# Filler transposes on the tensor engine at stalls in the GLA, KV, attention and router phases

A Trainium2 kernel in raw Bass, reviewed for correctness before it was run.

## The reference

~~~python
import jax, jax.numpy as jnp
from jax import lax
import numpy as np
D_MODEL = 1024
BATCH = 1
SEQ = 256
DEPTH = 2
DEC_BATCH = 8
DEC_SEQ = 1
PAST_LEN = 256
PAGE_SIZE = 128
N_A_LAYERS = DEPTH // 2
N_B_LAYERS = DEPTH - N_A_LAYERS
N_DENSE = (DEPTH + 1) // 2
N_MOE = DEPTH // 2
GLA_HEADS = 4
GLA_KEY_DIM = D_MODEL // 2
GLA_VAL_DIM = D_MODEL
GLA_DK = GLA_KEY_DIM // GLA_HEADS
GLA_DV = GLA_VAL_DIM // GLA_HEADS
GLA_GATE_RANK = 16
GLA_GATE_NORM = 16.0
GLA_CHUNK = 64
GLA_IN_DIM = 2 * GLA_KEY_DIM + 2 * GLA_VAL_DIM + GLA_GATE_RANK
SB_HEADS = 16
SB_HEAD_DIM = D_MODEL // SB_HEADS
SB_QBLOCK = 128
SB_BIAS_INIT = -7.0
D_FF = 2816
N_EXPERTS = 8
TOP_K = 2
D_FF_EXPERT = 3584
EPS = 1e-6
kernel_name = "yoco_gla_stickbreaking_adaln_decoder_step"
def rmsnorm(x, g):
    xf = x.astype(jnp.float32)
    y = xf * lax.rsqrt(jnp.mean(xf * xf, axis=-1, keepdims=True) + EPS)
    return (y * g.astype(jnp.float32)).astype(x.dtype)
def modulate(h, shift, scale):
    return h * (1 + scale[:, None, :]) + shift[:, None, :]
def gla_scan(q, k, v, log_a, s0):
    B, L = q.shape[:2]
    C = min(GLA_CHUNK, L)
    n = -(-L // C)
    pad = n * C - L
    def prep(t):
        t = jnp.pad(t.astype(jnp.float32), ((0, 0), (0, pad), (0, 0), (0, 0)))
        return t.reshape(B, n, C, t.shape[2], t.shape[3]).swapaxes(0, 1)
    qc, kc, vc, ac = prep(q), prep(k), prep(v), prep(log_a)
    causal = jnp.tril(jnp.ones((C, C), dtype=bool))[None, :, :, None, None]
    def step(S, inp):
        qi, ki, vi, ai = inp
        b = jnp.cumsum(ai, axis=1)
        o_inter = jnp.einsum('bthk,bhkv->bthv', qi * jnp.exp(b), S)
        diff = b[:, :, None] - b[:, None, :]
        decay = jnp.exp(jnp.where(causal, diff, -jnp.inf))
        scores = jnp.einsum('bthk,bshk,btshk->bhts', qi, ki, decay)
        o_intra = jnp.einsum('bhts,bshv->bthv', scores, vi)
        b_last = b[:, -1]
        S = jnp.exp(b_last)[..., None] * S + jnp.einsum('bshk,bshv->bhkv', ki * jnp.exp(b_last[:, None] - b), vi)
        return S, o_inter + o_intra
    S, o = lax.scan(step, s0.astype(jnp.float32), (qc, kc, vc, ac))
    o = o.swapaxes(0, 1).reshape(B, n * C, o.shape[3], o.shape[4])[:, :L]
    return o, S
def gla_mixer(h, s0, w_in, w_gate2, b_gate, g_norm, w_out):
    B, L, _ = h.shape
    proj = h @ w_in
    q, k, v, g, r = jnp.split(proj, [GLA_KEY_DIM, 2 * GLA_KEY_DIM, 2 * GLA_KEY_DIM + GLA_VAL_DIM,
                                     2 * GLA_KEY_DIM + 2 * GLA_VAL_DIM], axis=-1)
    log_a = jax.nn.log_sigmoid((r @ w_gate2 + b_gate).astype(jnp.float32)) / GLA_GATE_NORM
    q = q.reshape(B, L, GLA_HEADS, GLA_DK) * (GLA_DK ** -0.5)
    k = k.reshape(B, L, GLA_HEADS, GLA_DK)
    v = v.reshape(B, L, GLA_HEADS, GLA_DV)
    o, S = gla_scan(q, k, v, log_a.reshape(B, L, GLA_HEADS, GLA_DK), s0)
    o = rmsnorm(o, g_norm).reshape(B, L, GLA_VAL_DIM).astype(h.dtype) * jax.nn.silu(g)
    return o @ w_out, S
def stick_breaking_attention(q, k, v, bias, q_offset):
    Lq = q.shape[1]
    bias_f = bias.astype(jnp.float32)[None, :, None, None]
    outs = []
    for start in range(0, Lq, SB_QBLOCK):
        stop = min(start + SB_QBLOCK, Lq)
        n_keys = q_offset + stop - 1
        qb = q[:, start:stop].astype(jnp.float32)
        kb = k[:, :n_keys].astype(jnp.float32)
        vb = v[:, :n_keys].astype(jnp.float32)
        z = jnp.einsum('bqhd,bkhd->bhqk', qb, kb) * (SB_HEAD_DIM ** -0.5) + bias_f
        t_pos = q_offset + jnp.arange(start, stop)
        s_pos = jnp.arange(n_keys)
        mask = s_pos[None, :] < t_pos[:, None]
        log1m = jnp.where(mask, jax.nn.log_sigmoid(-z), 0.0)
        later = lax.cumsum(log1m, axis=3, reverse=True) - log1m
        log_att = jnp.where(mask, log1m + z + later, -jnp.inf)
        outs.append(jnp.einsum('bhqk,bkhd->bqhd', jnp.exp(log_att), vb))
    return jnp.concatenate(outs, axis=1).astype(q.dtype)
def sb_mixer(h, k_all, v_all, q_offset, w_q, b_sb, w_out):
    B, L, _ = h.shape
    q = (h @ w_q).reshape(B, L, SB_HEADS, SB_HEAD_DIM)
    o = stick_breaking_attention(q, k_all, v_all, b_sb, q_offset)
    return o.reshape(B, L, D_MODEL) @ w_out
def shared_kv(x, c, kv_norm, kv_ada_w, kv_ada_b, kv_w):
    B, L, _ = x.shape
    shift, scale = jnp.split(jax.nn.silu(c) @ kv_ada_w + kv_ada_b, 2, axis=-1)
    h = modulate(rmsnorm(x, kv_norm), shift, scale)
    k, v = jnp.split(h @ kv_w, 2, axis=-1)
    return k.reshape(B, L, SB_HEADS, SB_HEAD_DIM), v.reshape(B, L, SB_HEADS, SB_HEAD_DIM)
def swiglu(h, w_gate_up, w_down):
    a, b = jnp.split(h @ w_gate_up, 2, axis=-1)
    return (jax.nn.silu(a) * b) @ w_down
def moe_swiglu(h, w_router, b_router, w_gate_up, w_down):
    logits = (h @ w_router).astype(jnp.float32) + b_router.astype(jnp.float32)
    top_val, top_idx = lax.top_k(logits, TOP_K)
    top_w = jax.nn.softmax(top_val, axis=-1)
    gates = jnp.sum(jax.nn.one_hot(top_idx, N_EXPERTS, dtype=jnp.float32) * top_w[..., None], axis=-2)
    gates = gates.astype(h.dtype)
    y = jnp.zeros_like(h)
    for e in range(N_EXPERTS):
        y = y + gates[..., e:e + 1] * swiglu(h, w_gate_up[e], w_down[e])
    return y
def trunk(x, c, gla_s0, past_k, past_v, p):
    q_offset = past_k.shape[1]
    new_states = []
    k_all = v_all = new_k = new_v = None
    for layer in range(DEPTH):
        sh1, sc1, g1, sh2, sc2, g2 = jnp.split(jax.nn.silu(c) @ p['ada_w'][layer] + p['ada_b'][layer], 6, axis=-1)
        h = modulate(rmsnorm(x, p['norm_mix'][layer]), sh1, sc1)
        if layer < N_A_LAYERS:
            out, S = gla_mixer(h, gla_s0[layer], p['gla_w_in'][layer], p['gla_w_gate2'][layer],
                               p['gla_b_gate'][layer], p['gla_norm'][layer], p['gla_w_out'][layer])
            new_states.append(S)
        else:
            bi = layer - N_A_LAYERS
            out = sb_mixer(h, k_all, v_all, q_offset, p['sb_w_q'][bi], p['sb_b'][bi], p['sb_w_out'][bi])
        x = x + g1[:, None, :] * out
        h = modulate(rmsnorm(x, p['norm_ffn'][layer]), sh2, sc2)
        if layer % 2 == 0:
            f = swiglu(h, p['ffn_w_gate_up'][layer // 2], p['ffn_w_down'][layer // 2])
        else:
            f = moe_swiglu(h, p['moe_w_router'][layer // 2], p['moe_b_router'][layer // 2],
                           p['moe_w_gate_up'][layer // 2], p['moe_w_down'][layer // 2])
        x = x + g2[:, None, :] * f
        if layer == N_A_LAYERS - 1:
            new_k, new_v = shared_kv(x, c, p['kv_norm'], p['kv_ada_w'], p['kv_ada_b'], p['kv_w'])
            k_all = jnp.concatenate([past_k.astype(new_k.dtype), new_k], axis=1)
            v_all = jnp.concatenate([past_v.astype(new_v.dtype), new_v], axis=1)
    shf, scf = jnp.split(jax.nn.silu(c) @ p['final_ada_w'] + p['final_ada_b'], 2, axis=-1)
    y = modulate(rmsnorm(x, p['final_norm']), shf, scf)
    return y, new_k, new_v, jnp.stack(new_states)
def setup_inputs(seed: int = 0) -> dict:
    key = jax.random.key(seed)
    ks = iter(jax.random.split(key, 40))
    def nrm(shape, scale):
        return jax.random.normal(next(ks), shape, jnp.float32) * scale
    def gain(shape):
        return 1.0 + nrm(shape, 0.02)
    n_pages = PAST_LEN // PAGE_SIZE
    n_pool = (DEC_BATCH * n_pages * 5) // 4
    d = D_MODEL
    out = {}
    out['x_prompt'] = nrm((BATCH, SEQ, d), 1.0)
    out['x_sample'] = nrm((DEC_BATCH, DEC_SEQ, d), 1.0)
    out['cache_k'] = nrm((n_pool, PAGE_SIZE, SB_HEADS, SB_HEAD_DIM), 1.0)
    out['cache_v'] = nrm((n_pool, PAGE_SIZE, SB_HEADS, SB_HEAD_DIM), 1.0)
    out['state_gla'] = nrm((N_A_LAYERS, DEC_BATCH, GLA_HEADS, GLA_DK, GLA_DV), 0.5)
    out['page_table'] = jax.random.permutation(next(ks), n_pool)[:DEC_BATCH * n_pages].reshape(
        DEC_BATCH, n_pages).astype(jnp.int32)
    out['c_prompt'] = nrm((BATCH, d), 1.0)
    out['c_sample'] = nrm((DEC_BATCH, d), 1.0)
    out['ada_w'] = nrm((DEPTH, d, 6 * d), 0.5 * d ** -0.5)
    out['ada_b'] = nrm((DEPTH, 6 * d), 0.02)
    out['norm_mix'] = gain((DEPTH, d))
    out['norm_ffn'] = gain((DEPTH, d))
    out['gla_w_in'] = nrm((N_A_LAYERS, d, GLA_IN_DIM), d ** -0.5)
    out['gla_w_gate2'] = nrm((N_A_LAYERS, GLA_GATE_RANK, GLA_KEY_DIM), GLA_GATE_RANK ** -0.5)
    out['gla_b_gate'] = nrm((N_A_LAYERS, GLA_KEY_DIM), 0.02)
    out['gla_norm'] = gain((N_A_LAYERS, GLA_DV))
    out['gla_w_out'] = nrm((N_A_LAYERS, GLA_VAL_DIM, d), GLA_VAL_DIM ** -0.5)
    out['kv_norm'] = gain((d,))
    out['kv_ada_w'] = nrm((d, 2 * d), 0.5 * d ** -0.5)
    out['kv_ada_b'] = nrm((2 * d,), 0.02)
    out['kv_w'] = nrm((d, 2 * d), d ** -0.5)
    out['sb_w_q'] = nrm((N_B_LAYERS, d, d), d ** -0.5)
    out['sb_b'] = SB_BIAS_INIT + nrm((N_B_LAYERS, SB_HEADS), 0.1)
    out['sb_w_out'] = nrm((N_B_LAYERS, d, d), d ** -0.5)
    out['ffn_w_gate_up'] = nrm((N_DENSE, d, 2 * D_FF), d ** -0.5)
    out['ffn_w_down'] = nrm((N_DENSE, D_FF, d), D_FF ** -0.5)
    out['moe_w_router'] = nrm((N_MOE, d, N_EXPERTS), d ** -0.5)
    out['moe_b_router'] = nrm((N_MOE, N_EXPERTS), 0.01)
    out['moe_w_gate_up'] = nrm((N_MOE, N_EXPERTS, d, 2 * D_FF_EXPERT), d ** -0.5)
    out['moe_w_down'] = nrm((N_MOE, N_EXPERTS, D_FF_EXPERT, d), D_FF_EXPERT ** -0.5)
    out['final_norm'] = gain((d,))
    out['final_ada_w'] = nrm((d, 2 * d), 0.5 * d ** -0.5)
    out['final_ada_b'] = nrm((2 * d,), 0.02)
    return out
def reference(x_prompt, x_sample, cache_k, cache_v, state_gla, page_table, c_prompt, c_sample,
              ada_w, ada_b, norm_mix, norm_ffn, gla_w_in, gla_w_gate2, gla_b_gate, gla_norm, gla_w_out,
              kv_norm, kv_ada_w, kv_ada_b, kv_w, sb_w_q, sb_b, sb_w_out, ffn_w_gate_up, ffn_w_down,
              moe_w_router, moe_b_router, moe_w_gate_up, moe_w_down, final_norm, final_ada_w, final_ada_b):
    p = dict(ada_w=ada_w, ada_b=ada_b, norm_mix=norm_mix, norm_ffn=norm_ffn, gla_w_in=gla_w_in,
             gla_w_gate2=gla_w_gate2, gla_b_gate=gla_b_gate, gla_norm=gla_norm, gla_w_out=gla_w_out,
             kv_norm=kv_norm, kv_ada_w=kv_ada_w, kv_ada_b=kv_ada_b, kv_w=kv_w, sb_w_q=sb_w_q, sb_b=sb_b,
             sb_w_out=sb_w_out, ffn_w_gate_up=ffn_w_gate_up, ffn_w_down=ffn_w_down,
             moe_w_router=moe_w_router, moe_b_router=moe_b_router, moe_w_gate_up=moe_w_gate_up,
             moe_w_down=moe_w_down, final_norm=final_norm, final_ada_w=final_ada_w, final_ada_b=final_ada_b)
    b_p = x_prompt.shape[0]
    gla0 = jnp.zeros((N_A_LAYERS, b_p, GLA_HEADS, GLA_DK, GLA_DV), jnp.float32)
    empty = jnp.zeros((b_p, 0, SB_HEADS, SB_HEAD_DIM), x_prompt.dtype)
    y_prompt, k_prompt, v_prompt, gla_prompt = trunk(x_prompt, c_prompt, gla0, empty, empty, p)
    b_s = x_sample.shape[0]
    past_k = cache_k[page_table].reshape(b_s, -1, SB_HEADS, SB_HEAD_DIM)
    past_v = cache_v[page_table].reshape(b_s, -1, SB_HEADS, SB_HEAD_DIM)
    y_sample, k_sample, v_sample, gla_sample = trunk(x_sample, c_sample, state_gla, past_k, past_v, p)
    return (y_prompt, y_sample, k_prompt, v_prompt, gla_prompt, k_sample, v_sample, gla_sample)
_drawn_inputs = setup_inputs
def setup_inputs(seed=0):
    import zlib
    import numpy as np
    out = dict(_drawn_inputs(seed))
    spreads = {}
    factors = {'cache_k': 6.302,
     'cache_v': 5.417,
     'gla_b_gate': 6.442,
     'gla_norm': 8.0,
     'kv_norm': 8.224,
     'sb_w_q': 4.09,
     'sb_b': 8.0,
     'moe_b_router': 23.035,
     'final_norm': 7.846,
     'norm_ffn': 4.913,
     'kv_ada_b': 2.898,
     'final_ada_b': 2.672}
    for name, (base, spread) in spreads.items():
        noise = np.random.default_rng([zlib.crc32(name.encode()), seed]).standard_normal(out[name].shape)
        drawn = base * np.exp(spread * noise) if base else spread * noise
        out[name] = __import__('jax').numpy.asarray(drawn.astype(out[name].dtype))
    for name, factor in factors.items():
        out[name] = (out[name] * factor).astype(out[name].dtype)
    return out
~~~

## The kernel before

This version passed the check below.

Parts that the change does not touch are left out, as marked.

~~~python
from contextlib import ExitStack
import concourse.bass as bass
from concourse import mybir
ALU = mybir.AluOpType
ACT = mybir.ActivationFunctionType
AX = mybir.AxisListType
F32 = mybir.dt.float32
F32R = mybir.dt.float32r
U32 = mybir.dt.uint32
I32 = mybir.dt.int32
P = 128
D = 1024
KC = D // P
TP = 256
NB = 8
T = TP + NB
TT = 3
TOK = [P, P, NB]
NC9 = 1 + NB
STRIP = 32
STRIPS = P // STRIP
GH, DK, DV, C = 4, 128, 256, 64
NCH = TP // C
HALF = C // 2
GR = 16
SH, SD = 16, 64
PAGES = 2
FF, FE, NE = 2816, 3584, 8
FFC, FEC = FF // P, FE // P
DOWN_ROWS = -(-FFC // KC)
EPS = 1e-6
EXP_CAP = 43.0
S0 = 4
S_UNITS = (2, 3)
RING = 3
UNITS = 4
QUART = 1024
AHEAD = UNITS - 1
CAP = 96
ROUNDS = 3
OUT = D // (ROUNDS + 1)
E_RING = 6
TILE = 4096
MIX0, FFN0, MIX1, KV, FFN1, FINAL = range(6)
IN_GLA, IN_GLA_OUT, IN_FFN, IN_Q, IN_KV, IN_SB_OUT = range(6)
IN_OF = {MIX0: IN_GLA, FFN0: IN_FFN, MIX1: IN_Q, KV: IN_KV}
SHORT, SHORT_IN = list(IN_OF), list(IN_OF.values())
LONG_NO = {MIX0: 0, FFN1: 1, FINAL: 2}
ROOT_NO = {MIX0: 0, FFN0: 1, MIX1: 2, FFN1: 3, FINAL: 4}
SHIFT = {MIX0: 0, FFN0: 24, KV: 96, MIX1: 48, FFN1: 72, FINAL: 112}
SCALE = {MIX0: 8, FFN0: 32, KV: 104, MIX1: 56, FFN1: 80, FINAL: 120}
GAIN = {MIX0: 0, FFN0: 16, KV: 32, MIX1: 8, FFN1: 24, FINAL: 40}
GATE = {MIX0: 16, FFN0: 40, MIX1: 64, FFN1: 88}
GLA_GAIN, GLA_BIAS, VEC_B = 48, 50, 54
ADA_ORDER = [0, 2, 1, 3, *range(4, 16), *range(24, 28), *range(16, 24), *range(28, 32)]
ADA_GROUPS = ((0, (0, 1)), (4, (2, 3)), (10, (4, 5)), (22, (6, 7)), (28, (2, 3)), (30, (0, 1)))
BESIDE_STATES = {1: 8, 3: 9}
BEHIND_SUMS = {FFN0: (10, 11), MIX1: (20, 21), KV: ()}
BESIDE_UP = {2: 12, 3: 13, 4: 14, 5: 15, 6: 16, 7: 17, 8: 18, 9: 19}
ADA_STARTS = [start for start, _ in ADA_GROUPS]
ADA_BANKS = [[banks for start, banks in ADA_GROUPS if start <= i][-1][i % 2] for i in range(len(ADA_ORDER))]
ADA_NEEDED = {MIX0: 4, FFN0: 10, MIX1: 16, KV: 20, FFN1: 26, FINAL: 32}
STREAM = ([("ada", i) for i in range(4)] + [("gla_in", i) for i in range(6)] + [("ada", i) for i in range(4, 10)]
# ... lines 64 to 70 left out
TILE_AT = {k: n for n, k in enumerate(STREAM)}
STAYS = {("ffn_up", 1): ("ada", 10), ("sb_q", 1): ("ada", 20)}
SLOT_AT, BEFORE = [], []
# ... lines 74 to 76 left out
BASE = SLOT_AT[-1] + 1
OLD_SLOTS = [(BASE + j) % RING for j in range(RING)]
LAST_IN = [max(n for n, s in enumerate(SLOT_AT) if s == slot) for slot in OLD_SLOTS]
HALVES = ((0, 512), (2048, 384))
HALF_TILES = 4
UP_TILES = 4 * HALF_TILES
DOWN_CHUNKS = (4, 4, 4, 4, 3, 3, 3, 3)
PER_E = UP_TILES + len(DOWN_CHUNKS)
CHUNKS = ((0, 8), (8, 8), (16, 12))
TURN_AT = {9: 0, 11: 1, 17: 2}
ROWS_TURN_AT = 21
EARLY_AT = 19
WORK = 13 * 1024 + 96
WORK3 = WORK - 3 * P - SH
SPLIT = [t for t in STREAM if t[0] not in ("k_cache", "v_cache", "ada")]
UNIT_AT = {t: 4 * n for n, t in enumerate(SPLIT)}
LATE = [UNIT_AT[kind, 0] + m for kind in ("gla_in", "gla_out", "sb_out") for m in range(AHEAD)]
NU = 4 * len(SPLIT)
BLOCKS = ([("gla_in", i) for i in range(24)] + [("gla_out", i) for i in range(8)] + [("ffn_up", i) for i in range(44)]
          + [("ffn_down", i) for i in range(8)] + [("sb_q", i) for i in range(8)] + [("kv", i) for i in range(16)]
          + [("sb_out", i) for i in range(8)])
BLOCK_AT = {k: n for n, k in enumerate(BLOCKS)}
BY_ACT = ("gla_in", "kv", "sb_q")
NEVER = -1.0e30
ELSEWHERE = 1000.0
Q_ROWS = 3
PAGES_DURING = {4: (0, 0), 5: (0, 1), 6: (1, 0), 7: (1, 1), 9: (0, 2), 10: (0, 3), 11: (1, 2), 12: (1, 3), 14: (0, 4), 15: (0, 5)}
PAGES_AFTER = (((1, 4), (1, 5)), ((0, 6), (0, 7), (1, 6), (1, 7)))
ADA_DURING = {0: 22, 1: 23, 3: 24, 4: 25, 6: 26, 7: 27}
OWN_DURING = {2: 0, 3: 1, 5: 2, 6: 3}
TURNS = [(t, q) for q in range(4) for t in range(TT)]
TURN_AFTER = {5: 0, 6: 1, 7: 2, 9: 3, 10: 4, 11: 5, 13: 6, 14: 7, 15: 8}
def build(nc, A, O, cap=CAP):
    y_prompt, y_sample, k_prompt, v_prompt, gla_prompt, k_sample, v_sample, gla_sample = O
    ctx = ExitStack()
    with ctx:
        def sb(name, shape, dt=F32):
            return ctx.enter_context(nc.sbuf_tensor(name, shape, dt))
        def sem(name):
            return ctx.enter_context(nc.semaphore(name))
# ... lines 117 to 120 left out
        s_hi, s_lo = [[stage.enter_context(nc.sbuf_tensor(f"s_{part}{i}", [P, GH, DV], F32)) for i in range(UNITS)]
# ... lines 122 to 124 left out
        e_ring = [stage.enter_context(nc.sbuf_tensor(f"e_ring{i}", [P, TILE], F32)) for i in range(2)]
# ... lines 126 to 152 left out
        psum = ctx.enter_context(nc.psum_tensor("psum", [P, 8 * 512], F32))
        pb = [psum[:, i * 512:(i + 1) * 512] for i in range(8)]
        stages = ctx.enter_context(ExitStack())
        def st_sb(stage, name, shape, dt=F32):
            return stage.enter_context(nc.sbuf_tensor(name, shape, dt))
# ... lines 158 to 238 left out
        q_scratch = nc.dram_tensor("q_scratch", [NB, D], F32)[:]
        h_rows = nc.dram_tensor("h_rows", [T, D], F32)[:]
        expert_out = nc.dram_tensor("expert_out", [(NE - 1) * CAP, D], F32)[:]
        expert_gated = nc.dram_tensor("expert_gated", [(NE - 1) * CAP, D], F32)[:]
        last_rows = nc.dram_tensor("last_rows", [3, D], F32)[:]
# ... lines 244 to 307 left out
        S = {}
# ... lines 309 to 311 left out
        named("consts", "c_zero", "small_loaded", "c_loaded", "x_loaded", "vec_turned", "vec_kept",
# ... lines 313 to 321 left out
              "os_done", "state_stored", "act_ready", "act_hi_ready", "kv_turned",
              "kv_kept", "kv_stored", "qs_turned", "qs_kept", "q_stored", *(f"q_row{i}_loaded" for i in range(Q_ROWS)),
              "att_consts", "bias_ready", "z_s_ready",
              "prod0_ready", "prod1_ready", "z_done", "soft_ready",
# ... lines 326 to 479 left out
        def _(eng):
# ... lines 481 to 543 left out
            for g in range(STRIPS):
# ... lines 545 to 549 left out
                eng.memset(sel_own[lo:lo + STRIP, at0:at0 + 1], 1.0).then_inc(S["att_consts"], 1)
            eng.wait_ge(S["qs_kept"], 1)
            eng.dma_start(q_scratch, qs_tok).then_inc(S["q_stored"], 16)
            eng.wait_ge(S["q_stored"], 16)
# ... lines 554 to 606 left out
                    eng.wait_ge(S["y_e_sent"], 64 * (e + 1))
                    eng.nop().then_inc(S["y_kept_free"], 1)
                for t in range(TT):
                    if t == 2:
                        eng.wait_ge(S["x_final"], 1)
                    for c in range(2):
                        eng.indirect_dma_start(back[t][0:TOK[t], c, :], None, expert_gated if t < 2 else expert_out,
                                               row_index(row_back, t, c)).then_inc(S[f"y_back{t}"], 16)
            with eng.Else():
                for t in range(TT):
                    eng.wait_ge(S["y_kept"], 2 * t + 2)
                    dst_y = (y_prompt[0, t * P:(t + 1) * P, :] if t < 2 else y_sample.rearrange("b s d -> (b s) d"))
                    eng.dma_start(dst_y, ytok[0:TOK[t], t, :]).then_inc(S["y_stored"], 16)
            for b in range(NB):
                eng.wait_ge(S[f"s0_moved{b}"], 32)
            eng.wait_ge(S["state_stored"], 16)
            eng.wait_ge(S["kv_stored"], 16 * 6)
            eng.wait_ge(S["y_stored"], 16 * TT)
        @block.tensor
        def _(eng):
            eng.wait_ge(S["consts"], 11 + STRIPS)
            eng.wait_ge(S["c_silu"], 1)
            for k in range(KC):
                last = eng.transpose(pb[5][:, k * 16:k * 16 + NC9], csilu[:, k * P:(k + 1) * P], ident[0:NC9, 0:NC9])
            last.then_inc(S["c_turned"], 1)
            eng.wait_ge(S["x_loaded"], 16 * TT)
            for k in range(KC):
                if k >= 2:
                    eng.wait_ge(S["x_kept"], k - 1)
                for t in range(TT):
                    n = TOK[t]
                    last = eng.transpose(pb[6 + k % 2][:, t * P:t * P + n], xtok[0:n, t, k * P:(k + 1) * P], ident[0:n, 0:n])
                last.then_inc(S["x_turned"], 1)
            def has_unit(n):
                eng.wait_ge(S["lo_ready"], n + 1)
            def ada_turn(i):
                eng.wait_ge(S["ada_copied"], i + 1)
                for j in range(4):
                    last = eng.transpose(pb[ADA_BANKS[i]][:, j * P:(j + 1) * P], ada_row[:, i % 2, j * P:(j + 1) * P], ident[:])
                last.then_inc(S["ada_turned"], 1)
            def ada_strips(i, half):
                for g in range(STRIPS):
                    k = half * STRIPS + g
                    last = eng.matmul(pb[ADA_BANKS[i]][g * STRIP:(g + 1) * STRIP, :], c_pad[:, k, :],
                                      cols8(slot("ada", i))[:, k, :], start=half == 0, stop=half == 1)
                    if half == 1:
                        last.then_inc(S["ada_done"], 1)
            def ada_whole(i):
                landed(eng, "ada", i)
                ada_strips(i, 0)
                ada_strips(i, 1)
            def ada_behind(m):
                eng.wait_ge(S["ada_kept"], BEHIND_SUMS[m][0])
                for i in BEHIND_SUMS[m]:
                    ada_whole(i)
            def turn_behind(m, i):
                if i < len(BEHIND_SUMS[m]):
                    ada_turn(BEHIND_SUMS[m][i])
            def ada(lo, hi, ends=False):
                for u in range(lo, hi):
                    i, j = u // 4, u % 4
                    if j == 0 and i >= 1 and i in ADA_STARTS:
                        eng.wait_ge(S["ada_kept"], i)
                    elif j == 0 and i >= 2:
                        eng.wait_ge(S["ada_kept"], i - 1)
                    if j == 1:
                        landed(eng, "ada", i)
                    if j % 2 == 1:
                        ada_strips(i, j // 2)
                    if j == 1 and i not in ADA_STARTS:
                        ada_turn(i - 1)
# ... lines 678 to 813 left out
                        eng.wait_ge(S["outer_done"], STRIPS * b + g - 1)
                    last = eng.matmul(pb[g % 2][:, g // 2 * DV:(g // 2 + 1) * DV], k_rows[rows_g, b, :],
                                      rows_kv[rows_g, P:3 * P], start=True, stop=True)
                    last.then_inc(S["outer_done"], 1)
            def outputs_s(b):
                eng.wait_ge(S["s_updated"], b + 1)
                if b == 0:
                    eng.wait_ge(S["q_pad_ready"], 1)
                    eng.wait_ge(S["o_scaled"], 1)
                for g in range(GH):
                    last = eng.matmul(pb[4][g * STRIP:(g + 1) * STRIP, 0:DV], q_pad[:, g, b * STRIP:(b + 1) * STRIP],
                                      s0[b][:, g, :], start=b == 0, stop=b == NB - 1, skip_group_check=True)
                    last.then_inc(S["os_done"], 1)
            def turn_o(t):
                eng.wait_ge(S["o_scaled"], 2)
                if t == 1:
                    eng.wait_ge(S["o_gated"], 2)
                for k in range(KC):
                    last = eng.transpose(pb[6 + k % 2][:, k // 2 * P:(k // 2 + 1) * P], o_tok[:, t, k * P:(k + 1) * P], ident[:])
                last.then_inc(S["o_turned"], 1)
            AFTER_IN = {17: (turn_v, 0), 18: (scores_o,), 20: (turn_v, 1), 21: (turn_kv_s,), 22: (updates, 0), 23: (updates, 1)}
            project("gla_in", 6, IN_GLA, first=1, then=lambda i: i in AFTER_IN and AFTER_IN[i][0](*AFTER_IN[i][1:]))
            eng.wait_ge(S["kept_act"], 24)
            ada(16, 20)
            updates(2)
            ada(20, 24)
            updates(3)
            outer(0)
            outputs(0)
            ada(24, 28)
            outputs(1)
            outer(1)
            ada(28, 32)
            for b in range(NB):
                outputs_s(b)
                if b + 2 < NB:
                    outer(b + 2)
                if b in (3, 5):
                    turn_o(b // 4)
                if b in BESIDE_STATES:
                    ada(4 * BESIDE_STATES[b], 4 * BESIDE_STATES[b] + 4)
            ada_turn(9)
            eng.wait_ge(S["os_scaled"], 1)
            for a in range(2):
                last = eng.transpose(pb[5][:, a * P:(a + 1) * P], o_s[:, a * P:(a + 1) * P], ident[:])
            last.then_inc(S["os_turned"], 1)
            eng.wait_ge(S["ada_kept"], 10)
            project("gla_out", 2, IN_GLA_OUT)
            sum_squares(FFN0)
            ada_behind(FFN0)
            def behind_up(i):
                turn_behind(FFN0, i)
                if i % 4 == 0 and i // 4 in BESIDE_UP:
                    ada_turn(BESIDE_UP[i // 4])
            for i in range(11):
                if i in BESIDE_UP:
                    eng.wait_ge(S["ada_kept"], BESIDE_UP[i])
                    ada_whole(BESIDE_UP[i])
                project("ffn_up", i + 1, IN_FFN, first=i, then=behind_up)
            for i in range(2 * DOWN_ROWS):
                half, r = i // DOWN_ROWS, i % DOWN_ROWS
                ks = chunks_of("ffn_down", i)
                for j in range(4):
                    n, u = BLOCK_AT["ffn_down", 4 * half + j], UNIT_AT["ffn_down", i] + j
                    has_unit(u)
                    if r == 0:
                        free_bank(n)
                    wh, wl = unit(w_hi, "ffn_down", u, ks), unit(w_lo, "ffn_down", u, ks)
                    for k in range(ks):
                        f = KC * r + k
                        if half == 0 and j == 0:
                            eng.wait_ge(S["act_ready"], f + 1)
                        last = three(pb[n % 4][:, 0:T], wh[:, k, :], wl[:, k, :], act_hi[:, f, :], act_lo[:, f, :],
                                     f == 0, f == FFC - 1)
                    last.then_inc(S["unit_used"], 1)
            sum_squares(MIX1)
            ada_behind(MIX1)
            project("sb_q", 2, IN_Q, then=lambda i: turn_behind(MIX1, i))
            def turn_kv(i):
                t, q = TURNS[i]
                n = TOK[t]
                eng.wait_ge(S["kept_act"], empt[BLOCK_AT["kv", 4 * q + 3]][1])
                if i >= 2:
                    eng.wait_ge(S["kv_kept"], i - 1)
                for j in range(4):
                    last = eng.transpose(pb[6 + i % 2][0:n, j * P:(j + 1) * P], kvq[:, 4 * q + j, t * P:t * P + n], ident[:])
                last.then_inc(S["kv_turned"], 1)
            eng.wait_ge(S["kept_act"], empt[BLOCK_AT["sb_q", 7]][1])
            eng.wait_ge(S["ada_kept"], 22)
            for j in range(8):
                last = eng.transpose(pb[4 + j // 4][0:NB, (j % 4) * P:(j % 4 + 1) * P], kvq[:, 16 + j, TP:T], ident[:])
            last.then_inc(S["qs_turned"], 1)
            def behind_kv(i):
                if i in TURN_AFTER:
                    if TURN_AFTER[i] == 0:
                        eng.wait_ge(S["ada_kept"], 22)
                    turn_kv(TURN_AFTER[i])
            project("kv", 4, IN_KV, then=behind_kv)
            def z_products(g):
                if g >= 2:
                    eng.wait_ge(S["p_exp"], g - 1)
                to = [pb[2 * (g % 2) + a] for a in range(2)]
                heads = [slice(a * SD, (a + 1) * SD) for a in range(2)]
                for a in range(2):
                    eng.matmul(to[a][:, 0:384], sixty_fourth[:], bias_r[:, 2 * g + a:2 * g + a + 1].to_broadcast([P, 384]),
                               start=True, stop=False, skip_group_check=True)
                for a in range(2):
                    eng.matmul(to[a][:, 0:256].rearrange("p (s t) -> p s t", s=2), ident_r[:],
                               never[:].unsqueeze(1).to_broadcast([P, 2, P]), start=False, stop=False, skip_group_check=True)
                for n, (s, t) in enumerate(((0, 0), (1, 1), (0, 1))):
                    for a in range(2):
                        last = eng.matmul(to[a][:, n * P:(n + 1) * P], kvq[heads[a], g, s * P:(s + 1) * P],
                                          kvq[heads[a], 16 + g, t * P:(t + 1) * P], start=False, stop=True,
                                          skip_group_check=True)
                last.then_inc(S["z_done"], 1)
            def later_sums(g):
                eng.wait_ge(S["l_ready"], g + 1)
                lg = l_buf[:, g % 2, :, :]
                for a in range(2):
                    eng.matmul(pb[2 * (g % 2) + a][:, 0:384], neg_after[:], lg[:, a, :], start=False, stop=False,
                               skip_group_check=True)
                for a in range(2):
                    last = eng.matmul(pb[2 * (g % 2) + a][:, 256:384], neg_ones[:], lg[:, a, P:2 * P], start=False, stop=True,
                                      skip_group_check=True)
                last.then_inc(S["rc_done"], 1)
            def values(g):
                eng.wait_ge(S["p_exp"], g + 1)
                eng.wait_ge(S["hl_ready"], IN_SB_OUT * KC + g)
                pg = p_buf[:, g % 2, :, :]
                to = [pb[4][a * SD:(a + 1) * SD, 0:TP] for a in range(2)]
                v = [slice(D + (2 * g + a) * SD, D + (2 * g + a + 1) * SD) for a in range(2)]
                for n, (s, t) in enumerate(((0, 0), (0, 1), (1, 1))):
                    for a in range(2):
# ... lines 947 to 966 left out
                for j in range(4):
                    last = eng.matmul(rows_s.rearrange("p (a j) b -> p a j b", a=2)[:, :, j, 2 * i:2 * i + 2],
                                      own_v.rearrange("p h d -> p (h d)")[:, j * P:(j + 1) * P],
                                      sel_own.rearrange("p (a o) -> p a o", a=2), start=True, stop=True, skip_group_check=True)
                last.then_inc(S["os_done_all"], 1)
            eng.wait_ge(S["kept_act"], empt[BLOCK_AT["kv", 15]][1])
            eng.wait_ge(S["att_consts"], 4 + 2 * STRIPS)
            eng.wait_ge(S["bias_ready"], 2)
            G = SH // 2
            z_products(0)
            z_products(1)
            for i in range(9, 12):
                turn_kv(i)
            for g in range(G + 1):
                if g < G:
                    later_sums(g)
                if g in OWN_DURING and OWN_DURING[g] >= 1:
                    own_rows(OWN_DURING[g] - 1, g - 1)
                if g == 0:
                    eng.wait_ge(S["kv_kept"], 12)
                    eng.wait_ge(S["qs_kept"], 1)
                if g >= 1:
                    values(g - 1)
                if g in ADA_DURING:
                    ada(4 * ADA_DURING[g], 4 * ADA_DURING[g] + 4, ends=g == G - 1)
                if g + 2 < G:
                    z_products(g + 2)
                if g == 1:
                    eng.wait_ge(S["l_s"], 1)
                    neg = pb[5][:, 0:P].rearrange("p (b h) -> p b h", b=NB), pb[5][:, P:2 * P].rearrange("p (b h) -> p b h", b=NB)
                    eng.matmul(neg[0], neg_after[:], ls[:, 0, :, :], start=True, stop=False, skip_group_check=True)
                    eng.matmul(neg[0], neg_ones[:], ls[:, 1, :, :], start=False, stop=True, skip_group_check=True)
                    eng.matmul(neg[1], neg_after[:], ls[:, 1, :, :], start=True, stop=True, skip_group_check=True).then_inc(S["rcs_done"], 1)
                if g in OWN_DURING:
                    values_s(OWN_DURING[g])
            own_rows(NB // 2 - 1, G)
            eng.wait_ge(S["os_lo"], 1)
            project("sb_out", 2, IN_SB_OUT)
            sum_squares(FFN1)
            eng.wait_ge(S["kept_dve"], empt[-1][1])
            eng.wait_ge(S["ada_kept"], 28)
            ada_whole(28)
            ada_whole(29)
            def turn_h(i):
                t, a = i // 2, i % 2
                if i >= 2:
                    eng.wait_ge(S["h_tok_kept"], i - 1)
                for j in range(4):
                    last = eng.transpose(pb[6 + i % 2][0:TOK[t], j * P:(j + 1) * P], h[:, 4 * a + j, t * P:t * P + TOK[t]], ident[:])
                last.then_inc(S["h_tok_turned"], 1)
            eng.wait_ge(S["hs_ready"], FFN1 + 1)
            for k in range(KC):
                eng.wait_ge(S["h_ready"], LONG_NO[FFN1] * KC + k + 1)
                last = eng.matmul(pb[4][0:NE, 0:T], w_router[:, k, :], h[:, k, :], start=k == 0, stop=k == KC - 1)
            last.then_inc(S["logits_done"], 1)
            ada_turn(28)
            ada_turn(29)
            eng.wait_ge(S["lg_kept"], 1)
            for t in range(TT):
                last = eng.transpose(pb[5][0:TOK[t], t * NE:(t + 1) * NE], lg8[:, t * P:t * P + TOK[t]], ident[0:NE, 0:NE])
            last.then_inc(S["lg_turned"], 1)
            for i in range(2 * TT):
                turn_h(i)
            eng.wait_ge(S["gates_ready"], 1)
            for t in range(TT):
                n = TOK[t]
                to = pb[5][0:n, t * NE:(t + 1) * NE]
                eng.matmul(to, before[0:n, 0:n], chosen[0:n, t, :], start=True, stop=t == 0)
                for s in range(t):
                    eng.matmul(to, ones[:, 0:n], chosen[:, s, :], start=False, stop=s == t - 1)
            for t in range(TT):
                n = TOK[t]
                last = eng.matmul(pb[5][:, TT * NE:(TT + 1) * NE], ones[0:n, :], chosen[0:n, t, :], start=t == 0, stop=t == 2)
            last.then_inc(S["count_done"], 1)
            ada_whole(30)
            def find(e, bank):
                for t in range(TT):
                    last = eng.matmul(bank[0:CAP, 2 * e:2 * e + 2], picks[0:TOK[t], e * TT + t, :], token_r[0:TOK[t], t, :],
                                      start=t == 0, stop=t == TT - 1)
                return last
            eng.wait_ge(S["rows_placed"], 1)
            find(0, pb[4]).then_inc(S["rows_found"], 1)
            ada_whole(31)
            ada_turn(30)
            for lo, hi, value in ((1, 4, 3), (4, NE, 4)):
                eng.wait_ge(S["rows_placed"], value)
                for e in range(lo, hi):
                    last = find(e, pb[3])
            last.then_inc(S["rows_found"], 1)
            ada_turn(31)
            eng.wait_ge(S["most_ready"], 1)
            busiest = eng.value_load(most[0:1, 0:1], min_val=0, max_val=T)
            with eng.If(busiest <= cap):
                eng.wait_ge(S["last_gains"], 1)
                for n, row in enumerate((mod[:, GATE[FFN1]:GATE[FFN1] + KC, 0], gain[:, FINAL, :, 0],
                                         mod[:, SHIFT[FINAL]:SHIFT[FINAL] + KC, 0])):
                    last = eng.transpose(pb[2][0:KC, n * P:(n + 1) * P], row, ident[:])
                last.then_inc(S["once_turned"], 1)
                def turn_rows(bank0):
                    for a in range(2):
                        for k in range(4):
                            last = eng.transpose(pb[bank0 + a][:, k * CAP:(k + 1) * CAP], xe_rows[:, (4 * a + k) * P:(4 * a + k + 1) * P],
                                                 ident[0:CAP, 0:CAP])
                        last.then_inc(S["xe_turned"], 1)
                def turn(part):
                    lo, n = CHUNKS[part]
                    bank0 = 0 if part == 2 else 6
                    base, width = HALVES[lo // 16]
                    for c in range(lo, lo + n):
                        r, at0 = divmod(c * P - base, width)
                        to = pb[bank0 + (c - lo) // 4][:, (c - lo) % 4 * CAP:((c - lo) % 4 + 1) * CAP]
                        if r < ROUNDS:
                            last = eng.transpose(to, act_e[0:CAP, r * width + at0:r * width + at0 + P], ident[0:CAP, 0:CAP])
                            continue
                        for s in range(ROUNDS):
                            last = eng.transpose(to[:, s * STRIP:(s + 1) * STRIP], act_e[CAP:P, s * width + at0:s * width + at0 + P],
                                                 ident[CAP:P, CAP:P])
                    last.then_inc(S["turned"], 1)
                def rounds(outs, tokens, j, k, width, first, stop, opens=(0, 1, 2)):
                    for r in range(ROUNDS):
                        start = first and r in opens
                        w, rest = expert_cols(j, k, r * width, width), expert_cols(j, k, ROUNDS * width, width)
                        for g in range(ROUNDS):
                            strip = slice(g * STRIP, (g + 1) * STRIP)
                            eng.matmul(outs[r][strip, :], tokens[:, strip], w, start=start, stop=stop, skip_group_check=True)
                        last = eng.matmul(outs[r][CAP:P, :], tokens[:, r * STRIP:(r + 1) * STRIP], rest, start=start, stop=stop,
# ... lines 1093 to 1095 left out
                def turn_x():
                    for i in range(4):
                        t, a = i // 2, i % 2
                        bank = (0, 1, 4, 5)[i]
                        if bank == 4:
                            eng.wait_ge(S["rows_placed"], 2)
                        for j in range(4):
                            last = eng.transpose(pb[bank][:, j * P:(j + 1) * P], x[:, 4 * a + j, t * P:(t + 1) * P], ident[:])
                        last.then_inc(S["once_turned"], 1)
                def turn_place():
# ... lines 1106 to 1112 left out
                            n = TOK[t]
                            at0 = (s // 2) * T + t * P
                            last = eng.matmul(pb[2 + s % 2][CAP:P, at0:at0 + n] if s < 2 or t < 1 else
                                              pb[3][CAP:P, T + (t - 1) * P:T + (t - 1) * P + n],
                                              place_tok[0:n, t, s * STRIP:(s + 1) * STRIP], ident[0:n, 0:n],
                                              start=True, stop=True, skip_group_check=True)
                    last.then_inc(S["once_turned"], 1)
                def turn_early_s():
                    eng.wait_ge(S["x_final"], 3)
                    for k in range(KC):
                        last = eng.transpose(pb[4][:, k * NB:(k + 1) * NB], back[2][0:NB, 1, k * P:(k + 1) * P], ident[0:NB, 0:NB])
                    last.then_inc(S["back_turned"], 1)
                def last_samples():
                    eng.wait_ge(S["y_e_kept"], NE)
                    for k in range(KC):
                        to = pb[5][:, k * NB:(k + 1) * NB]
                        if k < 2 * ROUNDS:
                            last = eng.matmul(to, y_e[0:CAP, k * P:(k + 1) * P], place[0:CAP, 0, TP:T], start=True, stop=True)
                            continue
                        for s in range(ROUNDS):
                            at0 = s * OUT + (k - 2 * ROUNDS) * P
                            last = eng.matmul(to, y_e[CAP:P, at0:at0 + P], place[CAP:P, s, TP:T], start=s == 0, stop=s == ROUNDS - 1)
                    last.then_inc(S["back_turned"], 1)
                def last_tokens(t):
                    tokens = slice(t * P, (t + 1) * P)
                    eng.wait_ge(S["y_g_kept"], 2 * NE - 1)
                    eng.matmul(pb[2 * t], place[0:CAP, 0, tokens], y_g[0:CAP, 0:512], start=True, stop=True)
                    eng.matmul(pb[2 * t + 1][:, 0:OUT], place[0:CAP, 0, tokens], y_g[0:CAP, 512:512 + OUT], start=True, stop=True)
                    eng.wait_ge(S["y_g_kept"], 2 * NE)
                    for s in range(ROUNDS):
                        last = eng.matmul(pb[2 * t + 1][:, OUT:2 * OUT], place[CAP:P, s, tokens], y_g[CAP:P, s * OUT:(s + 1) * OUT],
                                          start=s == 0, stop=s == ROUNDS - 1)
                    last.then_inc(S["back_turned"], 1)
                turn_x()
                turn_place()
                eng.wait_ge(S["expert_rows"], 16)
                turn_rows(6)
                eng.wait_ge(S["once_kept"], 5)
                eng.wait_ge(S["rows_placed"], 7)
                for e in range(NE):
                    eng.wait_ge(S["xe_act_kept"], e + 1)
                    eng.wait_ge(S["xe_dve_kept"], e + 1)
                    for j in range(PER_E):
                        if j < UP_TILES:
                            half, s, tile = j // (2 * HALF_TILES), j % (2 * HALF_TILES) // HALF_TILES, j % HALF_TILES
                            if tile == 0 and s == 0 and e + half >= 1:
                                eng.wait_ge(S["e_silu"], 2 * e + half)
                            if tile == 0 and s == 1 and e + half >= 1:
                                eng.wait_ge(S["gate_up_kept"], 2 * e + half)
                            if tile == 0 and s == 1 and e + half == 0:
                                eng.wait_ge(S["rows_placed"], 5)
                            expert_landed(eng, e, j)
                            width = HALVES[half][1]
                            outs = [pb[3 * s + r][:, 0:width] for r in range(ROUNDS)]
                            for n in range(2):
                                k = 2 * tile + n
                                last = rounds(outs, xe[:, k, :], j, n, width, k == 0, k == KC - 1)
                        else:
                            i = j - UP_TILES
                            if i in (0, 4):
                                eng.wait_ge(S["at_act_kept"], 3 * e + 2 + i // 4)
                                eng.wait_ge(S["at_dve_kept"], 3 * e + 2 + i // 4)
                            expert_landed(eng, e, j)
                            for k in range(DOWN_CHUNKS[i]):
                                c = sum(DOWN_CHUNKS[:i]) + k
                                last = rounds(down_outs, at[:, c, :], j, k, OUT, c == 0, c == FEC - 1, opens=(0, 2))
                        last.then_inc(S["tile_used"], 1)
                        if j in TURN_AT:
                            part = TURN_AT[j]
                            eng.wait_ge(S["gate_up_kept"], 2 * e + 1 + part // 2)
                            if part == 0 and e >= 1:
# ... lines 1184 to 1254 left out
        def _(eng):
# ... lines 1256 to 1466 left out
            eng.copy(qs_tok[:, 0:512], pb[4][0:NB, :])
            eng.copy(qs_tok[:, 512:D], pb[5][0:NB, :]).then_inc(S["qs_kept"], 1)
            def keep_kv(i):
                t, q = TURNS[i]
# ... lines 1471 to 1486 left out
            G = SH // 2
# ... lines 1488 to 1540 left out
            with eng.If(busiest <= cap):
                def keep_rows(count, bank=3):
                    eng.wait_ge(S["xe_turned"], count)
                    eng.copy(xe[:, 0:4, :], pb[bank][:, 0:4 * CAP].rearrange("p (k c) -> p k c", k=4)).then_inc(S["xe_act_kept"], 1)
                eng.wait_ge(S["once_turned"], 1)
                eng.copy(last_kept, pb[2][0:KC, 0:3 * P]).then_inc(S["once_kept"], 1)
# ... lines 1547 to 1552 left out
                keep_rows(1, 6)
                def keep_turned(bank, lo):
                    return eng.copy(at[:, lo:lo + 4, :], pb[bank][:, 0:4 * CAP].rearrange("p (k c) -> p k c", k=4))
                def one_expert(it):
                    for half in range(2):
# ... lines 1558 to 1616 left out
        def _(eng):
# ... lines 1618 to 1951 left out
            G = SH // 2
# ... lines 1953 to 2053 left out
            with eng.If(busiest <= cap):
# ... lines 2055 to 2080 left out
                eng.tensor_copy(row_from[0:CAP, 1:NE], pb[3][0:CAP, 2:2 * NE].rearrange("p (e n) -> p e n", n=2)[:, :, 0]).then_inc(S["rows_placed"], 2)
                def keep_rows(count, bank=4):
                    eng.wait_ge(S["xe_turned"], count)
                    eng.tensor_copy(xe[:, 4:KC, :], pb[bank][:, 0:4 * CAP].rearrange("p (k c) -> p k c", k=4)).then_inc(S["xe_dve_kept"], 1)
                def gate_rows():
                    most_cols = ROUNDS * OUT
# ... lines 2087 to 2130 left out
                xs, hs = x[:, :, TP:T], h[:, :, TP:T]
                def add_samples(bank):
                    got = pb[bank][:, 0:KC * NB].rearrange("p (k b) -> p k b", b=NB)
                    link(eng.tensor_tensor(tmp8[:], got, mod[:, GATE[FFN1]:GATE[FFN1] + KC, 1:NC9], ALU.mult))
                    link(eng.tensor_tensor(xs, xs, tmp8[:], ALU.add))
# ... lines 2136 to 2195 left out
_OUTS = [(1, TP, D), (NB, 1, D), (1, TP, SH, SD), (1, TP, SH, SD), (1, 1, GH, DK, DV), (NB, 1, SH, SD), (NB, 1, SH, SD),
         (1, NB, GH, DK, DV)]
def kernel(**inputs):
# ... lines 2199 to 2204 left out
    for name in inputs:
        a = _np.ascontiguousarray(inputs[name])
        arrays[f"in_{name}"] = a
        ins[name] = nc.dram_tensor(f"in_{name}", a.shape, _mybir.dt.from_np(a.dtype), kind="ExternalInput").ap()
    outs = [nc.dram_tensor(f"out_{i}", s, F32, kind="ExternalOutput").ap() for i, s in enumerate(_OUTS)]
# ... lines 2210 to 2213 left out
~~~

## The change

The tensor engine's clock falls back to half rate after an idle window, so matmul bursts that follow a wait start slowly. The change adds `keep_array_busy(bank, n)`, which issues `n` transposes of the identity into the first 128 columns of a PSUM bank nobody needs at that moment. Calls stand at the known stalls: beside the sample states, before `gla_out`, inside the `kv` projection, at the end of attention, before the router, and before the expert loop. No result is read from these transposes, so the outputs should stay the same; the array is meant to stay warm.

~~~diff
--- before.py
+++ after.py
@@ -638,8 +638,11 @@
                     last = eng.transpose(pb[6 + k % 2][:, t * P:t * P + n], xtok[0:n, t, k * P:(k + 1) * P], ident[0:n, 0:n])
                 last.then_inc(S["x_turned"], 1)
             def has_unit(n):
                 eng.wait_ge(S["lo_ready"], n + 1)
+            def keep_array_busy(bank, n):
+                for _ in range(n):
+                    eng.transpose(pb[bank][:, 0:P], ident[:], ident[:])
             def ada_turn(i):
                 eng.wait_ge(S["ada_copied"], i + 1)
                 for j in range(4):
                     last = eng.transpose(pb[ADA_BANKS[i]][:, j * P:(j + 1) * P], ada_row[:, i % 2, j * P:(j + 1) * P], ident[:])
@@ -845,20 +848,25 @@
             outer(1)
             ada(28, 32)
             for b in range(NB):
                 outputs_s(b)
+                if b in (0, 2, 4):
+                    keep_array_busy(5, 8)
                 if b + 2 < NB:
                     outer(b + 2)
                 if b in (3, 5):
                     turn_o(b // 4)
                 if b in BESIDE_STATES:
                     ada(4 * BESIDE_STATES[b], 4 * BESIDE_STATES[b] + 4)
+            keep_array_busy(5, 12)
             ada_turn(9)
+            keep_array_busy(5, 8)
             eng.wait_ge(S["os_scaled"], 1)
             for a in range(2):
                 last = eng.transpose(pb[5][:, a * P:(a + 1) * P], o_s[:, a * P:(a + 1) * P], ident[:])
             last.then_inc(S["os_turned"], 1)
             eng.wait_ge(S["ada_kept"], 10)
+            keep_array_busy(0, 20)
             project("gla_out", 2, IN_GLA_OUT)
             sum_squares(FFN0)
             ada_behind(FFN0)
             def behind_up(i):
@@ -907,8 +915,11 @@
                 if i in TURN_AFTER:
                     if TURN_AFTER[i] == 0:
                         eng.wait_ge(S["ada_kept"], 22)
                     turn_kv(TURN_AFTER[i])
+                if i in (7, 8):
+                    eng.wait_ge(S["qs_kept"], 1)
+                    keep_array_busy(5, 20)
             project("kv", 4, IN_KV, then=behind_kv)
             def z_products(g):
                 if g >= 2:
                     eng.wait_ge(S["p_exp"], g - 1)
@@ -998,9 +1009,11 @@
                     eng.matmul(neg[0], neg_ones[:], ls[:, 1, :, :], start=False, stop=True, skip_group_check=True)
                     eng.matmul(neg[1], neg_after[:], ls[:, 1, :, :], start=True, stop=True, skip_group_check=True).then_inc(S["rcs_done"], 1)
                 if g in OWN_DURING:
                     values_s(OWN_DURING[g])
+            keep_array_busy(7, 6)
             own_rows(NB // 2 - 1, G)
+            keep_array_busy(7, 18)
             eng.wait_ge(S["os_lo"], 1)
             project("sb_out", 2, IN_SB_OUT)
             sum_squares(FFN1)
             eng.wait_ge(S["kept_dve"], empt[-1][1])
@@ -1013,8 +1026,9 @@
                     eng.wait_ge(S["h_tok_kept"], i - 1)
                 for j in range(4):
                     last = eng.transpose(pb[6 + i % 2][0:TOK[t], j * P:(j + 1) * P], h[:, 4 * a + j, t * P:t * P + TOK[t]], ident[:])
                 last.then_inc(S["h_tok_turned"], 1)
+            keep_array_busy(0, 24)
             eng.wait_ge(S["hs_ready"], FFN1 + 1)
             for k in range(KC):
                 eng.wait_ge(S["h_ready"], LONG_NO[FFN1] * KC + k + 1)
                 last = eng.matmul(pb[4][0:NE, 0:T], w_router[:, k, :], h[:, k, :], start=k == 0, stop=k == KC - 1)
@@ -1053,8 +1067,9 @@
                 for e in range(lo, hi):
                     last = find(e, pb[3])
             last.then_inc(S["rows_found"], 1)
             ada_turn(31)
+            keep_array_busy(6, 12)
             eng.wait_ge(S["most_ready"], 1)
             busiest = eng.value_load(most[0:1, 0:1], min_val=0, max_val=T)
             with eng.If(busiest <= cap):
                 eng.wait_ge(S["last_gains"], 1)
@@ -1144,8 +1159,9 @@
                                           start=s == 0, stop=s == ROUNDS - 1)
                     last.then_inc(S["back_turned"], 1)
                 turn_x()
                 turn_place()
+                keep_array_busy(6, 30)
                 eng.wait_ge(S["expert_rows"], 16)
                 turn_rows(6)
                 eng.wait_ge(S["once_kept"], 5)
                 eng.wait_ge(S["rows_placed"], 7)
~~~

## The check

The check is the build for the chip, then a run in the instruction-level simulator with its race detector on. The run must end, and the outputs must be finite and agree with the reference within bounds. The ways it can end:

A. it passes
B. a data race: two accesses to the same memory (SBUF, PSUM or DRAM) that nothing orders, a PSUM bank conflict among them
C. a semaphore race: a wait that different increments can meet, or an increment or clear that is not ordered with a wait and can change what the wait sees
D. deadlock or hang: instructions wait on each other for ever, whether the build finds the cycle, the simulator stops, or the run times out
E. NaN or inf turns up in an output or on the way
F. wrong values: finite, but they differ from the reference by more than the check allows
G. a read of memory that was never written or still holds another tile's data, or an access out of bounds
H. the build refuses the kernel: no space, an operand or instruction that the hardware rules do not allow, or a check of the builder such as low-precision accumulation
I. the chip stops the program with an error

## The review, before the run

Each filler writes `pb[bank][:, 0:P]` on all partitions and signals nothing. PE issue order covers earlier and later PE writes. The open question at each site is whether the last ACT or DVE reader of that bank is ordered before the filler.

**Operands.** `eng.transpose(pb[bank][:, 0:P], ident[:], ident[:])` has the same form and fp32 types as existing transposes. `ident` is covered by the `consts` wait. Values are 0 and 1, so no NaN arises.

**Written bits.** By the Trainium skill's PSUM page, a `first_mm` write clears a whole bank on the quadrants it touches. The long accumulation of `outputs_s` lives in `pb[4]`. No filler targets bank 4, and no group is open in a filled bank.

**Bank 5, states loop.** `outputs_s(0)` waits `o_scaled` >= 1 before the first filler. A 128-token tile of o needs 1024 columns, which is two banks. Tile 0 in banks 4 and 5 and tile 1 in 6 and 7 fits `turn_o` waiting for `o_scaled` 2. ADA 6 to 9 use banks 2 and 3. Safe, although `outputs` itself is not shown.

**Bank 0 before `gla_out`.** `outer` uses banks 0 and 1. `outputs_s(7)` waits `s_updated` 8, after every read of those products. Safe.

**Bank 5 in `behind_kv`.** ADA 21 is covered by `ada_kept` 22 and the q rows by the new `qs_kept` wait. ACT copies the q rows before `keep_kv` is defined. `turn_kv(2)` at block 7 already needs `kv_kept` 1, so the new wait adds no cycle. Safe.

**Bank 0 before the router.** `kept_dve` >= `empt[-1][1]` empties the projection banks. ADA 28 and 29 are in banks 2 and 3. Safe.

**Bank 6 before `most_ready` and before `expert_rows`.** `turn_h(4)` leaves h rows in bank 6, free at `h_tok_kept` 5. The last explicit wait, in `turn_h(5)`, is for 4. Later waits (`gates_ready`, `rows_placed`, `ada_copied` 31 and 32) probably imply 5 if the engine that keeps h also copies ADA 30. The shown code does not prove it.

**Bank 7 after attention: least trusted.** ADA 22 to 27 alternate between banks 6 and 7, so ADA 27 is in bank 7. It runs at g = 7 through `ada(..., ends=g == G - 1)`. With `ends` it is presumably turned there, filling all 512 columns of bank 7. The keeper must then read them and raise `ada_kept` to 28.

PE's remaining visible waits before `keep_array_busy(7, 6)` are those of `values(7)`: `p_exp` >= 8 and `hl_ready` >= 40 + 7 = 47. The first says the exponentials of g = 7 are done. The second says the values of g = 6 are split.

On PE, `values(6)` precedes ADA 27 within g = 7. A DVE stream that mirrors this order splits group 6 (`hl_ready` 47) and only then keeps ADA 27. Neither wait then covers that read.

The explicit `eng.wait_ge(S["ada_kept"], 28)` comes only after `sb_out`. Six transposes may therefore overwrite columns 0 to 127 of bank 7 while the keeper still reads modulation partial sums there. If `own_rows(NB // 2 - 1, G)` waits for `hl_ready` 48, as its second argument suggests, the following 18 fillers are better protected.

An unusual hidden order, with ADA 27 kept before group 6 is split, would close this gap. Even where simulated time happens to be kind, an ordering-based race detector would report a PE write against an unordered PSUM read. Moving the call behind `ada_kept` 28 would settle it.

**Semaphores.** The only new wait is on `qs_kept`, a single increment already used as a threshold. No counts change.

Chances: A 35, B 55, C 1, D 3, E 1, F 3, G 1, H 1, I 0.
Forecast: B.

## The result

The version failed with a data race.

~~~text
PsumBankConflict: PSUM bank conflict (core 0): DVE READ(psum) and the earlier PE WRITE(psum) both use PSUM bank 7, partitions 0-31, and nothing orders them: the earlier instruction is PE instruction #3917 and engine DVE is only synchronized with PE instructions through #3905. Two engines may not access one 2048-byte PSUM bank within the same 32-partition quadrant at the same time, reads included and whether or not their bytes overlap (here partitions 0-127 on PE and 0-127 on DVE): the bank is one single-ported RAM per partition and the hardware does not arbitrate. On trn2 the NEFF runs to completion and NRT reports TRAINIUM_NC_ERROR_TYPE_PSUM_COLLISION (NRT_EXEC_COMPLETED_WITH_ERR, code 1004), a colliding read can return corrupted data and a colliding Activation or DVE write is mostly dropped; measured for every pairing of a PE write, an Activation read or write and a DVE read or write in one block, clean across quadrants and across banks. Order the two with a semaphore wait, or put them on different banks. (neuron-cc's scheduler fences such pairs, in a pass concourse does not run; Tile serializes the accesses to each PSUM bank.)
Prior Instruction I-5519 :  PE Matmult out=[dt.float32@psum_set+3584:[[4096, 128], [1, 128]]] in=[dt.float32@ident_set:[[128, 128], [1, 128]], dt.float32@ident_set:[[128, 128], [1, 128]]] start_tensor_calc=True stop_tensor_calc=True is_transpose=True tile_size=(128, 128) tile_position=(0, 0) 
Current Instruction I-16006 : DVE TensorReduce wait:S[ada_turned]>=28 out=[dt.float32@mod_set+828:[[1152, 128], [1, 36]]] in=[dt.float32@psum_set+3584:[[4096, 128], [128, 4], [1, 9], [32, 4]]] op=AluOpType.add axis=AxisListType.X  update:S[dve_step]++1
~~~

## The repair

A later version passed the same check. Against the failing version:

~~~diff
--- before.py
+++ after.py
@@ -1004,21 +1004,21 @@
                     z_products(g + 2)
                 if g == 1:
                     eng.wait_ge(S["l_s"], 1)
                     neg = pb[5][:, 0:P].rearrange("p (b h) -> p b h", b=NB), pb[5][:, P:2 * P].rearrange("p (b h) -> p b h", b=NB)
                     eng.matmul(neg[0], neg_after[:], ls[:, 0, :, :], start=True, stop=False, skip_group_check=True)
                     eng.matmul(neg[0], neg_ones[:], ls[:, 1, :, :], start=False, stop=True, skip_group_check=True)
                     eng.matmul(neg[1], neg_after[:], ls[:, 1, :, :], start=True, stop=True, skip_group_check=True).then_inc(S["rcs_done"], 1)
                 if g in OWN_DURING:
                     values_s(OWN_DURING[g])
-            keep_array_busy(7, 6)
+            keep_array_busy(0, 6)
             own_rows(NB // 2 - 1, G)
-            keep_array_busy(7, 18)
+            keep_array_busy(0, 18)
             eng.wait_ge(S["os_lo"], 1)
             project("sb_out", 2, IN_SB_OUT)
             sum_squares(FFN1)
             eng.wait_ge(S["kept_dve"], empt[-1][1])
             eng.wait_ge(S["ada_kept"], 28)
             ada_whole(28)
             ada_whole(29)
             def turn_h(i):
                 t, a = i // 2, i % 2
~~~

## Why

**The fault.** ADA piece 27 lies in PSUM bank 7. `ADA_GROUPS` gives pieces 22 to 27 the banks `(6, 7)`, and 27 is odd. `ADA_DURING` ends with `7: 27`, so the piece is computed on PE at g = 7, with `ends=g == G - 1` true.

The message confirms the reader. The DVE `TensorReduce` waits `S[ada_turned]>=28` and reads from `psum_set+3584`, which is 7 * 512. It writes `mod_set+828`, which is 23 * 36, and `ADA_ORDER[27]` is 23. It is therefore the DVE step that keeps piece 27.

After piece 27, the visible PE code runs `values(7)` at g = 8 and then `keep_array_busy(7, 6)`. The fillers write columns 0 to 127 of bank 7. The visible waits in `values(7)` are `p_exp` >= 8 and `hl_ready` >= 47. The run shows that PE could pass them while DVE had not yet made this read. `eng.wait_ge(S["ada_kept"], 28)`, the wait that would cover it, stands only after `project("sb_out", 2, IN_SB_OUT)` and `sum_squares(FFN1)`.

On the other side, DVE's wait on `ada_turned` orders it behind the turning transposes and nothing later. The checker says DVE is synchronized with PE through #3905, while the filler is #3917. No wait on either engine orders the filler against this read, so a PE write and a DVE read share bank 7 unordered.

**More than a bank conflict.** The reduce pattern `[128, 4], [1, 9], [32, 4]` takes its first block from within columns 0 to 127 (0 to 8, 32 to 40, 64 to 72 and 96 to 104). The fillers overwrite all of columns 0 to 127 with the identity. A filler that lands first replaces partial sums of modulation column 92 (828 / 9), which lies in the `GATE[FFN1]` range of 88 to 95. The message names the filler as the earlier access. The run stopped at the conflict, so no wrong output was shown.

**The repair.** It changes only the two bank numbers after the attention loop, from 7 to 0. No filler then writes to bank 7 between the turn of piece 27 and the `ada_kept` 28 wait. `sb_out` starts at block 108; the body of `project` is left out, but the `ffn_down` loop picks its banks by `n % 4`, and `project` presumably does the same.

Bank 0 is free there as far as the lines show. `z_products` uses `pb[2 * (g % 2) + a]`, so group 6 is the last in bank 0 and group 7 uses banks 2 and 3. `values(7)` has already waited `p_exp` >= 8, past the exponentials of group 6. By that rule the first block of `sb_out` also goes to bank 0, behind the fillers in PE order.

This cures the fault: the overwritten columns and the shared bank are both gone, with no check switched off. The later version passed with all other fillers unchanged, so those sites did not cause this failure.

**Not settled.** Both calls on bank 7 write the same columns, so the message does not name which one holds #3917. The distance of 12 would fit six matmuls in `values(7)` plus six fillers, if #3905 is the last transpose of `ada_turn(27)` and waits are not numbered. The end of `values` is left out, so this is a fit and not a proof. Whether the second call also needed the change depends on waits inside `own_rows` that are left out.

## On a chip

Yes, this could do harm on a chip. By the Trainium skill's PSUM page, PE and DVE in one bank and quadrant at once raise a collision error (status 1004) and can corrupt the read. Even without a simultaneous access, the code lets a filler overwrite sums that DVE has yet to read.

## The review in hindsight

The forecast was right, and it named the right bank and piece. The call it named is the likely one, though the message does not settle which of the two calls on bank 7 holds #3917. The deciding step was to work out that "ADA 27 is in bank 7", list the waits PE still passes before `keep_array_busy(7, 6)`, and conclude "Neither wait then covers that read." Noting that `ada_kept` 28 is awaited only after `sb_out` completed the argument. The tool message bears this out with the wait on `ada_turned` >= 28 and the read at offset 3584.

The doubt left on bank 6 led to nothing: those fillers stayed, and the later version passed.

One remark went further than its support. "Moving the call behind `ada_kept` 28 would settle it" was not run. It also needs a check that DVE can keep piece 27 without anything PE issues after that new wait, such as `own_rows`. The repair that passed changed the bank instead.

## What to carry to other kernels

Filler work whose result nobody reads is still a write to its PSUM bank. For each site, find the earlier reads and writes of that bank by other engines, and for each a wait on the issuing engine that cannot pass before that access has completed. A wait on neighbouring work does not count unless it implies that completion, and one that stands later in the stream does not cover the filler. Check too that the next access by another engine is ordered behind the filler, and that no accumulation group is open in the bank. A bank whose earlier accesses are already covered by a wait passed is a candidate that needs no new wait on that side.
